# A change to a kernel

A Trainium2 kernel in raw Bass. Each change is traced through the code before it is run; then its result is given, and at the end why.

## The inputs

From the reference program:

~~~python
D_MODEL = 1024
BATCH = 1
SEQ = 512
DEPTH = 1
DILATED_GROUPS = ((128, 1), (512, 4), (2048, 16))
N_ATT_GROUPS = 3
ATT_HEADS_PER_GROUP = 4
ATT_HEAD_DIM = 128
ATT_WIDTH = N_ATT_GROUPS * ATT_HEADS_PER_GROUP * ATT_HEAD_DIM
ATT_OUT_WIDTH = ATT_HEADS_PER_GROUP * ATT_HEAD_DIM
ATT_Q_BLOCK = 128
ROPE_THETA = 500000.0
ROPE_DIMS = ATT_HEAD_DIM // 4
MLSTM_HEADS = 4
MLSTM_WIDTH = D_MODEL
MLSTM_HEAD_DIM = MLSTM_WIDTH // MLSTM_HEADS
MLSTM_CHUNK = 64
CONV_WIDTH = 4
D_FF = ((8 * D_MODEL // 3 + 127) // 128) * 128
RMS_EPS = 1e-6
COL_SIZES = (ATT_WIDTH, ATT_WIDTH, ATT_WIDTH, 2 * MLSTM_WIDTH, MLSTM_WIDTH, MLSTM_WIDTH,
             MLSTM_HEADS, MLSTM_HEADS, D_MODEL, D_MODEL)
IN_WIDTH = 3 * ATT_WIDTH + 4 * MLSTM_WIDTH + 2 * MLSTM_HEADS + 2 * D_MODEL
DEPTH_2 = 2
N_MIXERS = 2
N_HEADS = 16
HEAD_DIM = 64
N_KV_HEADS = 4
GROUP = N_HEADS // N_KV_HEADS
IDX_HEADS = 8
IDX_DIM = 64
TOPK_MAX = 256
Q_BLOCK = 128
ROPE_THETA_2 = 10000.0
CONV_WIDTH_2 = 3
def setup_inputs(seed=0):
    out = dict(first_inputs(seed))
    for name, value in second_inputs(seed + 1).items():
        if name != "x":
            out[name + "_2"] = value
    return out
def setup_inputs(seed=0):
    import zlib
    import numpy as np
    out = dict(_drawn_inputs(seed))
    spreads = {}
    factors = {'conv_b': 8.0,
     'mlstm_i_bias': 64.0,
     'ffn2_post_g': 3.201,
     'norm1_g_2': 6.359,
     'norm2_g_2': 8.0,
     'attn_q_norm_g_2': 8.0,
     'attn_k_norm_g_2': 8.0,
     'idx_k_ln_g_2': 8.0,
     'idx_k_ln_b_2': 8.0}
    for name, (base, spread) in spreads.items():
        noise = np.random.default_rng([zlib.crc32(name.encode()), seed]).standard_normal(out[name].shape)
        drawn = base * np.exp(spread * noise) if base else spread * noise
        out[name] = __import__('jax').numpy.asarray(drawn.astype(out[name].dtype))
    for name, factor in factors.items():
        out[name] = (out[name] * factor).astype(out[name].dtype)
    return out
~~~

## The kernel

This version passes the check below. Parts that the changes do not touch are left out, as marked.

~~~python
from contextlib import ExitStack
import numpy as np
import concourse.bass as bass
from concourse import mybir
F32 = mybir.dt.float32
F32R = mybir.dt.float32r
BF16 = mybir.dt.bfloat16
I32 = mybir.dt.int32
ALU = mybir.AluOpType
ACT = mybir.ActivationFunctionType
AX = mybir.AxisListType
P = 128
T = 512
D = 1024
DK = D // P
FF = 2816
FK = FF // P
EPS = 1e-6
NEG = -3.0e38
MASKED = -1.0e30
NRAW = 4
NSPL = 3
# ... lines 23 to 32 left out
STAGES = [
# ... lines 34 to 48 left out
def constants():
# ... lines 50 to 55 left out
    near, last = np.where(d >= 0, 0.0, MASKED), np.where(d <= 0, 0.0, MASKED)
# ... lines 57 to 75 left out
    turn = np.where(np.arange(32) < 16, -1.0, 1.0)[:, None]
# ... lines 77 to 80 left out
class Tally:
# ... lines 82 to 85 left out
    def tick(self, sem, *event, n=1):
        self.count[sem] += n
        if event:
            self.mark(sem, *event)
        return self.sems[sem], n
    def mark(self, sem, *event):
        assert event not in self.value, event
        self.value[event] = (sem, self.count[sem])
    def at(self, *event):
        return ("pe", 1) if self.known is None else self.known[event]
    def here(self, sem):
        return sem, self.count[sem]
class Waits:
    def __init__(self, engine, sems):
        self.engine, self.sems, self.made = engine, sems, {}
    def wait_ge(self, sem, value):
        if self.made.get(sem, 0) < value:
            self.made[sem] = value
            self.engine.wait_ge(self.sems[sem], value)
class Blank:
    def put(self, *a, **k):
        return self
    then_inc = wait_ge = dma_start = matmul = transpose = activation = put
    tensor_tensor = tensor_scalar = scalar_tensor_tensor = tensor_copy = reciprocal = tensor_reduce = put
    tensor_tensor_scan = max = match_replace = memset = put
class Behind:
    def __init__(self):
        self.work, self.busy, self.order, self.quarter = [], [False] * 8, [5, 6], 0
# ... lines 114 to 118 left out
        self.quarter = self.quarter % 4 + 1
# ... lines 120 to 122 left out
    def finish(self):
        while self.work:
            self.step()
    def bank(self):
        while True:
# ... lines 128 to 130 left out
                    self.order.remove(b)
                    self.order.append(b)
                    return b
# ... lines 134 to 139 stand in the diff
        if slot is None:
            slot = ring[0] % NSPL
            ring[0] += 1
            after = users.get(slot)
            users[slot] = len(out)
        out.append((pieces, nk, n, slot, after))
    def cols(w, c0, n=P, r0=0, nk=DK):
        put([(0, w[r0:r0 + nk * P, c0:c0 + n])], nk, n)
    def second(w, nk, where):
        for half in range(2):
            for e in range(nk // 2):
                tail = e - (nk // 2 - 4) if half and e >= nk // 2 - 4 else None
                pieces = [(0, w[2 * e * P:2 * (e + 1) * P, half * 512:(half + 1) * 512])]
                if tail is None:
                    put(pieces, 2, 512)
                elif tail == 0:
                    after = len(out) - 4 if nk > 8 else len(out) - 5
                    put(pieces, 2, 512, (where, 0), after)
                else:
                    put(pieces, 2, 512, (where, tail), after)
    def swiglu(wg, wu, wd):
# ... lines 161 to 167 stand in the diff
    for hd in range(4):
        for g in range(3):
            for base in (0, 1536, 3072):
                cols(w, base + (4 * g + hd) * P)
    for hd in range(4):
        for which in range(2):
            for c in range(2):
                cols(w, 4608 + (which * 8 + hd * 2 + c) * P)
        for base in (6656, 7680):
# ... lines 177 to 186 left out
    w = A["attn_w_in_2"][0]
    cols(w, 2048, 72)
    for c0 in (1536, 1664, 1792, 1920, 1280, 1408, 1024, 1152):
        cols(w, c0)
# ... lines 191 to 206 stand in the diff
ANGLES, SINES = F2 + 30, F2 + 42
NORMED = {1: 4.0, 2: 1.0, 3: 4.0}
GATED = {4: (0, 0), 5: (0, 1), 6: (1, 0), 7: (1, 1)}
# ... lines 210 to 223 stand in the diff
def vec(m, name, k=0):
    c = COL[name] + k
    return m["VT"][:, c:c + 1]
# ... lines 227 to 253 left out
def prob_part(m, p, e):
    W = (PAIRS[p][0] + 1) * P
# ... lines 256 to 264 left out
def tensor_program(pe, t, m):
    w, at, tick, behind = Waits(pe, t.sems), t.at, t.tick, Behind()
    PS, C, TS, SETS = m["PS"], m["C"], m["TS"], m["SETS"]
    ident, ones = C[:, C_ID:C_ID + P], C[:, C_ONE:C_ONE + P]
    plan, HH, HL = m["plan"], m["HH"], m["HL"]
    at_i = dict(chunk=0, side=0, avt=False, slow=False)
    free = {}
    def clear(b):
        if b in free:
            w.wait_ge(*at(*free[b]))
# ... lines 275 to 290 left out
        free[b] = ("ada mod", a)
# ... lines 292 to 295 left out
    def fm(x, b):
        hi, lo, name = x
        behind.quarter = 0
        i = at_i["chunk"]
        at_i["chunk"] += 1
        nk, wh, wl = plan[i][1], weight_part(m, "WH", i), weight_part(m, "WL", i)
# ... lines 302 to 314 left out
        free[b] = ("ev", i)
        flush_due(i)
        return i
    def turn(r, tb):
        for h in range(2):
            b = tb + 4 * h
            w.wait_ge(*at("y", r, tb, h))
            clear(b)
            for j in range(3):
                pe.transpose(PS[:, b, j * P:(j + 1) * P], m["Y"][:, tb % 2, h, j * P:(j + 1) * P], ident)
            pe.transpose(PS[:, b, 3 * P:4 * P], m["Y"][:, tb % 2, h, 3 * P:4 * P], ident).then_inc(*tick("pe", "tr", r, tb, h))
            free[b] = ("H", r, tb, h)
    def head(r, banks):
        i0 = at_i["chunk"]
        at_i["chunk"] += len(banks)
        def part(c, t0, nt):
            i, n, b, cols = i0 + c, plan[i0 + c][2], banks[c], slice(t0 * P, (t0 + nt) * P)
            wh, wl = weight_part(m, "WH", i), weight_part(m, "WL", i)
# ... lines 333 to 335 left out
            for k in range(DK):
# ... lines 337 to 340 left out
                ins = pe.matmul(PS[0:n, b, cols], wl[:, k, :], HH[:, k, cols], start=False, stop=k == DK - 1)
# ... lines 342 to 346 left out
        for half in range(2):
# ... lines 348 to 357 left out
    def down(r, x, nk):
        hi, lo, name = x
        n, i0 = nk // 2, at_i["chunk"]
        at_i["chunk"] += nk
        behind.finish()
        def piece(e, tb, half):
            i, ts = i0 + half * n + e, slice(tb * P, (tb + 1) * P)
            b, wh, wl = tb + 4 * half, weight_part(m, "WH", i), weight_part(m, "WL", i)
            w.wait_ge(*at("lo", i))
# ... lines 367 to 371 left out
            for j in range(2):
# ... lines 373 to 377 left out
                ins = pe.matmul(PS[:, b, :], hi[:, k, ts], wl[:, j, :], start=False, stop=k == nk - 1)
            return ins
        for half in range(2):
            for e in range(n - 4 * half):
                for tb in range(4):
                    ins = piece(e, tb, half)
                    if e == n - 1:
                        ins.then_inc(*tick("pe", "f", r, 0, tb))
                    elif tb == 3:
                        ins.then_inc(*tick("pe", "mm", i0 + half * n + e))
            if half == 0:
                t.mark("pe", "mm", i0 + n - 1)
        for tb in range(4):
            for e in range(n - 4, n):
                ins = piece(e, tb, 1)
                if e == n - 1:
                    ins.then_inc(*tick("pe", "f", r, 1, tb))
                elif tb == 3:
                    ins.then_inc(*tick("pe", "mm", i0 + n + e))
                if r < 7 and (tb, e) == (2, n - 4):
                    turn(r, 0)
                if r < 7 and (tb, e) == (3, n - 3):
                    turn(r, 1)
        t.mark("pe", "mm", i0 + 2 * n - 1)
        for b in range(8):
            free.pop(b, None)
# ... lines 404 to 409 stand in the diff
        clear(7)
        pe.transpose(PS[:, 7, c0:c0 + n], m["VS"][0:n, g, :], C[0:n, C_ID:C_ID + n]).then_inc(*tick("pe", "vt", g))
        free[7] = ("vec", g)
    def ffn(f, r, between=None):
        head(r, [0, 1, 2])
        for n in range(FK):
            for u in range(2):
                if at_i["chunk"] <= (F1, F2, F3, F4)[f] + 2 * n + u:
# ... lines 418 to 424 stand in the diff
    turn(0, 0)
    turn(0, 1)
    def later_vectors():
        for g in range(1, 4):
            w.wait_ge(*at("vs", g))
        for g in range(1, 4):
            c0, n = SIZES[g]
            ins = pe.transpose(PS[:, 7, c0:c0 + n], m["VS"][0:n, g, :], C[0:n, C_ID:C_ID + n])
        ins.then_inc(*tick("pe", "vt", 3))
        free[7] = ("vec", 3)
# ... lines 435 to 448 left out
        free[b] = ("avt",)
# ... lines 450 to 455 left out
    def to_tokens(i, dst, tok):
        b = yield from behind.bank()
        w.wait_ge(*at("ev", i))
        clear(b)
        for tb in range(3):
            pe.transpose(PS[:, b, tb * P:(tb + 1) * P], dst[:, tb * P:(tb + 1) * P], ident)
        pe.transpose(PS[:, b, 3 * P:4 * P], dst[:, 3 * P:4 * P], ident).then_inc(*tick("pe", "tt", i))
        free[b] = ("tok", i)
# ... lines 464 to 475 left out
    def attention(hd, s, tok):
        while len(tok) < 9:
            yield
        i0 = MIX + 1 + 9 * hd
# ... lines 480 to 483 left out
        for tb in range(4):
            b, k = 2 + tb // 2, max(0, tb - 1) * P
            clear(b)
            ins = pe.matmul(PS[:, b, 256 * (tb % 2):256 * (tb % 2) + 256], SETS[:, s, 0, tb * P:(tb + 1) * P],
                            SETS[:, s, 1, k:k + 256], start=True, stop=True)
        ins.then_inc(*tick("pe", "s near", hd))
        free[2] = free[3] = ("sm near", hd)
        for a in range(4):
            b = (4, 7)[a // 2]
            clear(b)
            for g in (1, 2):
                o = 256 * (a % 2) + P * (g - 1)
                ins = pe.matmul(PS[:, b, o:o + P], SETS[:, s, 2 * g, a * P:(a + 1) * P], SETS[:, s, 2 * g + 1, a * P:(a + 1) * P],
                                start=True, stop=True)
        ins.then_inc(*tick("pe", "s far", hd))
        free[4] = free[7] = ("sm far", hd)
# ... lines 500 to 504 left out
        for tb in range(4):
# ... lines 506 to 508 left out
        free[b] = ("moved read", hd)
# ... lines 510 to 517 left out
        for tb in range(4):
# ... lines 519 to 521 left out
        free[b] = ("back read", hd)
# ... lines 523 to 526 left out
        for n, turn in enumerate(TURNS):
# ... lines 528 to 548 left out
        free[7] = ("at", hd)
# ... lines 550 to 564 left out
        i0 = MIX + 37 + 8 * hd
# ... lines 566 to 570 left out
        free[b] = ("gap", hd, 3)
# ... lines 572 to 586 left out
        for tb in range(4):
# ... lines 588 to 591 left out
        free[b] = ("dn", hd)
# ... lines 593 to 608 left out
        for tb in range(3):
            pe.matmul(PS[:, b, tb:tb + 1], TS[:, 0, tb * P:(tb + 1) * P], ones[:, 0:1], start=True, stop=True)
        pe.matmul(PS[:, b, 3:4], TS[:, 0, 3 * P:4 * P], ones[:, 0:1], start=True, stop=True).then_inc(*tick("pe", "mc", hd))
        free[b] = ("mc read", hd)
# ... lines 613 to 619 left out
        free[b] = ("mrs", hd)
# ... lines 621 to 672 left out
        free[b] = ("turned", *key)
# ... lines 674 to 684 left out
        free[b] = ("ki centred",)
# ... lines 686 to 689 left out
        for tb in range(3):
            pe.transpose(PS[:, b, tb * 8:tb * 8 + 8], x[64:72, tb * P:(tb + 1) * P], C[64:72, C_ID + 64:C_ID + 72])
        pe.transpose(PS[:, b, 24:32], x[64:72, 3 * P:4 * P], C[64:72, C_ID + 64:C_ID + 72]).then_inc(*tick("pe", "wi t"))
        free[b] = ("wi",)
# ... lines 694 to 703 left out
        free[b] = ("ki std",)
# ... lines 705 to 712 left out
        for tb in BLOCKS[1:]:
# ... lines 714 to 731 left out
        for tb in range(4):
# ... lines 733 to 735 left out
        free[7] = ("rq read", c // 4)
# ... lines 737 to 744 left out
        free[b] = ("k std", c)
# ... lines 746 to 756 left out
        for tb in range(3):
            pe.transpose(PS[:, b, tb * P:(tb + 1) * P], x[:, tb * P:(tb + 1) * P], ident)
        pe.transpose(PS[:, b, 3 * P:4 * P], x[:, 3 * P:4 * P], ident).then_inc(*tick("pe", "v t", c))
        free[b] = ("vv", c)
# ... lines 761 to 764 left out
    def scores(p):
        tb, c = pairs[p]
        W = (tb + 1) * P
# ... lines 768 to 779 left out
        tb, c = pairs[p]
# ... lines 781 to 789 left out
        tb, c = pairs[p]
# ... lines 791 to 874 left out
def scalar_program(a, t, m):
    w, at, tick, here, behind = Waits(a, t.sems), t.at, t.tick, t.here, Behind()
    PS, C, TS, SETS, NB, Y = m["PS"], m["C"], m["TS"], m["SETS"], m["NB"], m["Y"]
    X, HH, F16, SM = m["X"], m["HH"], m["F16"], m["SM"]
    eps, plan = C[:, C_EPS:C_EPS + 1], m["plan"]
    at_i = dict(chunk=0, side=0, split=0, avt=False, slow=False)
    def act(out, of, func, *event, **k):
        return a.activation(out, of, func, **k).then_inc(*tick("act", *event))
# ... lines 883 to 898 left out
    def highs(upto):
        while at_i["split"] <= min(upto, CHUNKS - 1):
            j = at_i["split"]
            at_i["split"] += 1
            w.wait_ge(*at("raw", j))
            if plan[j][4] is not None:
                w.wait_ge(*at("mm", plan[j][4]))
            if plan[j][3] == ("D", 0):
                w.wait_ge(*at("values", 31, 1))
            act(weight_part(m, "WH", j), raw_part(m, j), ACT.Copy, "hi", j)
# ... lines 909 to 911 left out
        behind.quarter = 0
# ... lines 913 to 923 left out
    def col(c):
        return NB[:, c:c + 1]
    def square_x(r, tb):
        w.wait_ge(*at("x", r, tb))
        if tb > 1:
            w.wait_ge(*at("tr", r, tb - 2, 1))
        act(Y[:, tb % 2, :, :], X[:, tb, :].rearrange("p (h n) -> p h n", h=2), ACT.Square, accum_out=col(16 + tb))
        w.wait_ge(*here("act"))
        act(col(20 + tb), col(16 + tb), ACT.Sqrt, "xstd", r, tb, bias=eps, scale=1.0 / D)
# ... lines 933 to 940 left out
    def high_turned(r, tb):
        ts = slice(tb * P, (tb + 1) * P)
        for h in range(2):
            w.wait_ge(*at("tr", r, tb, h))
            ps = PS[:, tb + 4 * h, :].rearrange("p (k t) -> p k t", t=P)
            if r and r not in SHIFTED:
                act(HH[:, 4 * h:4 * h + 4, ts], ps, ACT.Copy, "H", r, tb, h, "hi")
                continue
            for j in range(4):
                k, event = 4 * h + j, ("H", r, tb, h, "hi") if j == 3 else ()
                if r:
                    act(HH[:, k, ts], ps[:, j, :], ACT.Identity, *event, bias=shift_column(m, r, k))
                else:
                    act(HH[:, k, ts], ps[:, j, :], ACT.Copy, *event, scale=vec(m, "ffn1_pre_g", k))
    def down(r, nk):
        n, i0 = nk // 2, at_i["chunk"]
# ... lines 957 to 963 left out
        a.activation(col(24), eps, ACT.Sqrt).then_inc(*tick("act"))
# ... lines 965 to 976 left out
        for tb in range(2):
# ... lines 978 to 990 left out
    def ffn(f, r):
        head()
        base = (F1, F2, F3, F4)[f]
        for n in range(FK):
            for u in range(2):
                if at_i["chunk"] <= base + 2 * n + u:
                    fm()
            s = TS[:, n % 2, :]
            w.wait_ge(*at("mm", base + 2 * n))
# ... lines 1000 to 1008 stand in the diff
    square_x(0, 1)
    w.wait_ge(*at("vec", 0))
    high_turned(0, 0)
    highs(0)
# ... lines 1013 to 1021 left out
    def gates():
# ... lines 1023 to 1025 left out
        w.wait_ge(*at("ev", MIX))
        act(nz, TS[0:4, 1, :], ACT.Abs)
        w.wait_ge(*here("act"))
        act(nz, nz, ACT.Exp, scale=-1.0)
        w.wait_ge(*here("act"))
# ... lines 1031 to 1040 left out
    def rope_first(i, dst, tok):
        yield
        e = len(ropes) % 2
        rows = TS[:, 5 + e, :]
        w.wait_ge(*at("ev", i))
# ... lines 1046 to 1048 left out
        a.dma_start(rows[0:16, :], dst[16:32, :]).then_inc(*tick(f"rot{e}", n=16))
# ... lines 1050 to 1086 left out
        near, far = small(m, "near"), small(m, "far")
# ... lines 1088 to 1090 left out
        for tb in range(4):
# ... lines 1092 to 1103 left out
        part = small(m, "part")
# ... lines 1105 to 1110 left out
        for n, turn in enumerate(TURNS):
# ... lines 1112 to 1139 left out
            act(raw_tile(m, len(raws)), PS[:, b, :], ACT.Copy, "ev", i)
# ... lines 1141 to 1204 left out
    first = [SETS[:, 0, 8, :], m["FG"][:, 0:T], m["FG"][:, T:2 * T]]
# ... lines 1206 to 1280 left out
    def indexer():
        while not {("qi", 0), ("qi", 1), ("qi", 2), ("qi", 3), "wi", "ki2"} <= known:
            yield
        rel, last = 0, None
        for tb in BLOCKS[1:]:
            W = (tb + 1) * P
# ... lines 1287 to 1332 left out
    def copied(i, b, key, turned, n=P, scale=1.0):
# ... lines 1334 to 1343 left out
        tb, c = pairs[p]
# ... lines 1345 to 1348 left out
    def turned(p):
        W = (pairs[p][0] + 1) * P
# ... lines 1351 to 1436 left out
def vector_program(v, t, m):
    w, at, tick, here, behind = Waits(v, t.sems), t.at, t.tick, t.here, Behind()
    PS, C, TS, SETS, NB, Y, GP, GN = (m[n] for n in ("PS", "C", "TS", "SETS", "NB", "Y", "GP", "GN"))
    X, HH, HL, F16, SM, VT, MOD, AVT = (m[n] for n in ("X", "HH", "HL", "F16", "SM", "VT", "MOD", "AVT"))
    ident, plan = C[:, C_ID:C_ID + P], m["plan"]
    at_i = dict(chunk=0, side=0, split=0, avt=False, slow=False)
    def tt(out, x, y, op, *event):
        return v.tensor_tensor(out, x, y, op).then_inc(*tick("dve", *event))
# ... lines 1445 to 1450 left out
    def copy(out, x, *event):
        return v.tensor_copy(out, x).then_inc(*tick("dve", *event))
    def recip(out, x, *event):
        return v.reciprocal(out, x).then_inc(*tick("dve", *event))
    def done():
        w.wait_ge(*here("dve"))
# ... lines 1457 to 1473 left out
    def lows(upto):
        while at_i["split"] <= min(upto, CHUNKS - 1):
            j = at_i["split"]
            at_i["split"] += 1
            if j in ON_POOL:
                continue
            w.wait_ge(*at("hi", j))
            tt(weight_part(m, "WL", j), raw_part(m, j), weight_part(m, "WH", j).bitcast(F32), ALU.subtract, "lo", j)
# ... lines 1482 to 1484 left out
        behind.quarter = 0
# ... lines 1486 to 1498 left out
    def low_part(out, of, hi, source, *event):
        w.wait_ge(*at(*source))
        tt(out, of, hi.bitcast(F32), ALU.subtract, *event)
    def col(c):
        return NB[:, c:c + 1]
    def half_x(tb, h):
        return X[:, tb, h * 512:(h + 1) * 512]
    def tiles(r):
        T0, T1, GA = m["T0"], m["T1t"], m["GA"]
        if r in GATED:
            w.wait_ge(*at("gp", r))
            w.wait_ge(*at("t0", r))
            tt(GP[:, :, :], GP[:, :, :], T0[:, :, :], ALU.add)
        if r in SHIFTED:
            w.wait_ge(*at("gn", r))
            w.wait_ge(*at("t1", r))
            w.wait_ge(*at("ga", r))
            stt(GN[:, :, :], GN[:, :, :], 1.0, T1[:, :, :], ALU.add, ALU.add)
            done()
            tt(GN[:, :, :], GN[:, :, :], GA[:, :, :], ALU.mult)
# ... lines 1519 to 1525 left out
        for tb in range(4):
# ... lines 1527 to 1532 left out
    def add(r, tb):
        if r in NORMED:
            w.wait_ge(*at("fs", r, 1, tb))
            tt(PS[:, 4 + tb, :], PS[:, 4 + tb, :], GP[:, 1, :], ALU.mult)
            w.wait_ge(*at("fstd", r, tb))
            recip(col(12 + tb), col(12 + tb))
            done()
            stt(half_x(tb, 0), PS[:, tb, :], col(12 + tb), half_x(tb, 0), ALU.mult, ALU.add)
            stt(half_x(tb, 1), PS[:, 4 + tb, :], col(12 + tb), half_x(tb, 1), ALU.mult, ALU.add, "x", r, tb)
        else:
            w.wait_ge(*at("f", r, 1, tb))
            tt(PS[:, 4 + tb, :], PS[:, 4 + tb, :], GP[:, 1, :], ALU.mult)
            done()
            tt(half_x(tb, 1), half_x(tb, 1), PS[:, 4 + tb, :], ALU.add, "x", r, tb)
    def norm(r, tb):
        w.wait_ge(*at("xstd", r, tb))
        recip(col(20 + tb), col(20 + tb))
        if r in SHIFTED or r in NORMED:
            w.wait_ge(*at("gn", r))
        done()
        for h in range(2):
            if r:
                stt(Y[:, tb % 2, h, :], half_x(tb, h), col(20 + tb), GN[:, h, :], ALU.mult, ALU.mult, "y", r, tb, h)
            else:
                ts1(Y[:, tb % 2, h, :], half_x(tb, h), col(20 + tb), ALU.mult, "y", r, tb, h)
    def low_turned(r, tb):
        ts_ = slice(tb * P, (tb + 1) * P)
        for h in range(2):
            w.wait_ge(*at("H", r, tb, h, "hi"))
            ps = PS[:, tb + 4 * h, :].rearrange("p (k t) -> p k t", t=P)
            if r and r not in SHIFTED:
                tt(HL[:, 4 * h:4 * h + 4, ts_], ps, HH[:, 4 * h:4 * h + 4, ts_].bitcast(F32), ALU.subtract, "H", r, tb, h)
                continue
            for j in range(4):
                k, event = 4 * h + j, ("H", r, tb, h) if j == 3 else ()
                hi = HH[:, k, ts_].bitcast(F32)
                if r:
                    stt(HL[:, k, ts_], ps[:, j, :], shift_column(m, r, k), hi, ALU.add, ALU.subtract, *event)
                else:
                    stt(HL[:, k, ts_], ps[:, j, :], vec(m, "ffn1_pre_g", k), hi, ALU.mult, ALU.subtract, *event)
    def down(r, nk):
        n, i0 = nk // 2, at_i["chunk"]
        at_i["chunk"] += nk
        behind.finish()
        for e in range(n):
            lows(i0 + e + 2)
        for e in range(2):
            if e < n - 4:
                lows(i0 + n + e + 2)
        if n == 4:
            lows(i0 + 2 * n - 1)
        first_half(r)
        for e in range(2, n - 4):
            lows(i0 + n + e + 2)
        lows(i0 + nk + 2)
        if r == 7:
            for tb in range(4):
                add(r, tb)
            return
        for tb in range(2):
            add(r, tb)
            norm(r, tb)
        low_turned(r, 0)
        add(r, 2)
        low_turned(r, 1)
        norm(r, 2)
        add(r, 3)
        norm(r, 3)
        low_turned(r, 2)
        low_turned(r, 3)
    def angles():
# ... lines 1604 to 1634 left out
        w.wait_ge(*at("row", 23))
        ts(m["SIN"], ang, SIN_MAX, -SIN_MAX, ALU.min, ALU.max, "angles")
    def ffn(f, r, between=None):
        head()
        base = (F1, F2, F3, F4)[f]
        for n in range(FK):
            for u in range(2):
                if at_i["chunk"] <= base + 2 * n + u:
                    fm()
# ... lines 1644 to 1649 stand in the diff
            t.mark("dve", "ev", base + 2 * n + 1)
# ... lines 1651 to 1657 stand in the diff
        copy(VT[:, c0:c0 + n], PS[:, 7, c0:c0 + n], "vec", g)
    turn_vectors(0)
    norm(0, 0)
    norm(0, 1)
# ... lines 1662 to 1676 left out
    def gates():
        ig, xf, nz, lf, cb = (TS[0:4, i, :] for i in range(5))
        w.wait_ge(*at("mm", MIX))
# ... lines 1680 to 1740 left out
        near, far, spread = small(m, "near"), small(m, "far"), small(m, "spread")
        moved, part, lowest = small(m, "moved"), small(m, "part"), small(m, "least")
# ... lines 1743 to 1804 left out
        for tb in range(4):
# ... lines 1806 to 1828 left out
        for which in range(2):
# ... lines 1830 to 1839 left out
        i0 = MIX + 37 + 8 * hd
# ... lines 1841 to 1886 left out
        for tb in range(3):
# ... lines 1888 to 1916 left out
    first = [SETS[:, 0, 8, :], m["FG"][:, 0:T], m["FG"][:, T:2 * T]]
# ... lines 1918 to 2015 left out
        for tb in BLOCKS[1:]:
# ... lines 2017 to 2034 left out
        for tb in BLOCKS[1:]:
# ... lines 2036 to 2103 left out
    def probs(p):
        tb, c = pairs[p]
        W = (tb + 1) * P
# ... lines 2107 to 2211 left out
def pool_program(g, t, m):
    w, at, tick, here, behind = Waits(g, t.sems), t.at, t.tick, t.here, Behind()
    TS, A, VS, ADA, ASUM, CA = m["TS"], m["A"], m["VS"], m["ADA"], m["ASUM"], m["CA"]
    at_i = dict(loaded=0)
    def tt(out, x, y, op, *event):
        return g.tensor_tensor(out, x, y, op).then_inc(*tick("pool", *event))
# ... lines 2218 to 2253 left out
        row = 0
# ... lines 2255 to 2280 left out
    at_i.update(chunk=DSA + 3, split=DSA + 5, slow=False)
    plan = m["plan"]
    def lows(upto):
        while at_i["split"] <= upto:
            j = at_i["split"]
            at_i["split"] += 1
            if j in ON_POOL:
                w.wait_ge(*at("hi", j))
                tt(weight_part(m, "WL", j), raw_part(m, j), weight_part(m, "WH", j).bitcast(F32), ALU.subtract, "lo", j)
# ... lines 2290 to 2364 left out
    for tile, n in ((k_tile, 2), (q_tile, 8)):
        for c in range(n):
            fm()
            gen = tile(c, take_x())
            next(gen)
            behind.work.append(gen)
# ... lines 2371 to 2376 stand in the diff
    return ap.rearrange("a j (r c) -> (a j r) c", c=P)
def sync_program(sp, t, m):
    w, at, tick = Waits(sp, t.sems), t.at, t.tick
    A, VS, RAW, plan = m["A"], m["VS"], m["RAW"], m["plan"]
    def load(j):
# ... lines 2382 to 2391 stand in the diff
    def tiles(r):
        if r in NORMED:
            all_tokens("gp", r, m["GP"], A[{1: "ffn1_post_g", 2: "mix_post_g", 3: "ffn2_post_g"}[r]])
        else:
            layer, j = GATED[r]
            c = (2 + 3 * j) * D
            if j == 0:
                w.wait_ge(*at("row", 12 * layer + 5))
            else:
                w.wait_ge(*at("row", 12 * layer + 11))
            all_tokens("gp", r, m["GP"], m["rows"][4 * layer + 2 * j + 1:4 * layer + 2 * j + 2, :])
            all_tokens("t0", r, m["T0"], A["ada_b_2"][layer:layer + 1, c:c + D])
        if r in SHIFTED:
            layer, j = SHIFTED[r]
            c = (1 + 3 * j) * D
            if j == 0:
                w.wait_ge(*at("row", 12 * layer + 3))
            else:
                w.wait_ge(*at("row", 12 * layer + 9))
            w.wait_ge(*at("ada sum", 23))
# ... lines 2412 to 2414 left out
        elif r in NORMED:
            all_tokens("gn", r, m["GN"], A[{1: "mix_pre_g", 2: "ffn2_pre_g"}[r]])
    sp.dma_start(m["C"][:, 0:C_LOW], m["cst"][:, 0:C_LOW]).then_inc(*tick("c", "c", n=16))
    sp.dma_start(m["X"][:, 0, :], A["x"][0, 0:P, :]).then_inc(*tick("x0", "x", 0, 0, n=16))
    sp.dma_start(VS[0:8, 0, :], rows(A["ffn1_pre_g"])).then_inc(*tick("vs0", n=16))
    sp.dma_start(VS[8:16, 0, :], rows(A["c_2"])).then_inc(*tick("vs0", "vs", 0, n=16))
    sp.dma_start(m["X"][:, 1, :], A["x"][0, P:2 * P, :]).then_inc(*tick("x1", "x", 0, 1, n=16))
    load(0)
    load(1)
    sp.dma_start(m["X"][:, 2, :], A["x"][0, 2 * P:3 * P, :]).then_inc(*tick("x2", "x", 0, 2, n=16))
    load(2)
    sp.dma_start(m["X"][:, 3, :], A["x"][0, 3 * P:4 * P, :]).then_inc(*tick("x3", "x", 0, 3, n=16))
    for j in range(3, CHUNKS):
# ... lines 2428 to 2433 left out
        if j == F2 + 49:
            w.wait_ge(*at("y", 2, 3, 1))
            w.wait_ge(*at("U", 1, FK - 1))
            w.wait_ge(*at("angles"))
            tiles(3)
        if j == DOUT + 3:
            w.wait_ge(*at("mask", BLOCKS[3]))
# ... lines 2441 to 2447 stand in the diff
            w.wait_ge(*at("CV", DK - 1))
# ... lines 2449 to 2465 stand in the diff
        base = 16512
        top = [base]
        def at(name, shape, dt, off):
            return nc.alloc_sbuf_tensor_at(name, shape, dt, offset=off)
        def new(name, shape, dt=F32):
# ... lines 2471 to 2476 left out
        mem = {}
        mem["X"] = new("X", [P, 4, D])
        ho = top[0]
# ... lines 2480 to 2486 left out
        def over(name, shape, dt, off):
            mem[name] = at(name, shape, dt, uo + off)
# ... lines 2489 to 2515 left out
        over("SC2", [P, 3 * P], F32, 44288)
        over("SC3", [P, 4 * P], F32, 47488)
        over("SCW", [P, T], F32, 49536)
# ... lines 2519 to 2524 stand in the diff
            over("WH" + name, [P, 4, 2, 512], F32R, hi)
            over("WL" + name, [P, 4, 2, 512], F32R, lo)
        mem["RAWD"] = at("RAWD", [P, NRAW, 2, 512], F32, top[0])
# ... lines 2528 to 2532 left out
        for name, slot in (("T0", 0), ("T1t", 2), ("GP", 4), ("GN", 6)):
# ... lines 2534 to 2547 left out
        mem["AVT"] = new("AVT", [P, 32])
        mem["IB"] = new("IB", [4, 1])
# ... lines 2550 to 2560 stand in the diff
            write(Blank(), count, mem)
        t = Tally(sems, count.value)
# ... lines 2563 to 2597 left out
        extra.append(nc.dram_tensor(name, a.shape, F32, kind="ExternalInput").ap())
# ... lines 2599 to 2602 left out
~~~

## The check

Each version is built for the chip and then run in the instruction-level simulator with its race detector on. The run must end, and the outputs must be finite and agree with the reference within bounds. A version can fail by a data race, a semaphore race, a deadlock, NaN or inf, wrong values, a read of memory that it has not written, or a refusal by the build. The simulator fills memory that was never written with NaN and refuses most reads of bytes that still belong to an earlier tile.

## Change 1, to the kernel above

~~~diff
--- before.py
+++ after.py
@@ -134,6 +134,22 @@
             yield
     def leave(self, b):
         self.busy[b] = False
+PAIRED = FK // 2
+LOADED = ([(mul, i) for i in range(4) for mul in (2, 6, 5, 1)] + [(mul, i) for mul in (2, 5, 1, 6) for i in (4, 5)]
+          + [(4, i) for i in range(6)] + [(3, i) for i in range(6)] + [(7, i) for i in (2, 3, 4, 5, 0, 1)])
+KEPT = [(7, i) for i in range(2, 6)]
+SUMS = {2: 0, 1: 1, 6: 2, 7: 3}
+PLAIN = {5: (0, 1), 3: (1, 1), 4: (1, 0)}
+def steps_of(i):
+    return range(2 * i, min(2 * i + 2, PAIRED))
+def quarter(A, f, half, column):
+    w = A["ffn_w_down_2"][f - 2].rearrange("(j b p) n -> p j b n", b=2, p=P)
+    return w[:, :, half, 512 * column:512 * column + 512]
+def sum_of(A, f, k):
+    return A["sums"][f - 2][k].rearrange("(j p) n -> p j n", p=P)
+def factor(A, f, mul, i):
+    ap = sum_of(A, f, SUMS[mul]) if mul in SUMS else quarter(A, f, *PLAIN[mul])
+    return ap[:, 2 * i:2 * i + len(steps_of(i)), :]
 def weight_chunks(A):
     out, ring, users = [], [0], {}
     def put(pieces, nk, n, slot=None, after=None):
@@ -161,7 +177,16 @@
         for n in range(FK):
             cols(wg, n * P)
             cols(wu, n * P)
-        second(wd, FK, "F")
+        if wd is not None:
+            second(wd, FK, "F")
+    def by_products(f):
+        first = len(out)
+        for mul, i in LOADED:
+            nk = len(steps_of(i))
+            if (mul, i) in KEPT:
+                put([(0, factor(A, f, mul, i))], nk, 512, ("S", KEPT.index((mul, i))), first + LOADED.index((4, 5)))
+            else:
+                put([(0, factor(A, f, mul, i))], nk, 512)
     swiglu(A["ffn1_w_gate"][0], A["ffn1_w_up"][0], A["ffn1_w_down"][0])
     w = A["w_in"][0]
     put([(0, w[:, 8704:8736]), (32, w[:, 8708:8740])], DK, 64)
@@ -191,16 +216,18 @@
     for c in range(8):
         cols(w, c * P)
     second(A["attn_w_out_2"][0], DK, "D")
-    swiglu(A["ffn_w_gate_2"][0], A["ffn_w_up_2"][0], A["ffn_w_down_2"][0])
+    swiglu(A["ffn_w_gate_2"][0], A["ffn_w_up_2"][0], None)
+    by_products(2)
     w = A["conv_w_in_2"][0]
     for n in range(DK):
         for j in (1, 2, 0):
             cols(w, j * D + n * P)
     second(A["conv_w_out_2"][0], DK, "K")
-    swiglu(A["ffn_w_gate_2"][1], A["ffn_w_up_2"][1], A["ffn_w_down_2"][1])
+    swiglu(A["ffn_w_gate_2"][1], A["ffn_w_up_2"][1], None)
+    by_products(3)
     return out
 F1, MIX, BR1, BR2, WOUT, F2, DSA, DOUT, F3, CONV, COUT, F4, CHUNKS = (
-    0, 66, 135, 151, 167, 175, 241, 258, 266, 332, 356, 364, 430)
+    0, 66, 135, 151, 167, 175, 241, 258, 266, 352, 376, 384, 470)
 ON_POOL = range(DSA + 5, DOUT + 2)
 FLUSH = (list(range(F1 + 8, F1 + 40, 7)) + list(range(MIX + 6, BR1 + 1, 7)) + [BR1 + 9, BR2 + 2, BR2 + 9]
          + list(range(F2 + 3, F2 + 40, 7)))
@@ -210,14 +237,30 @@
 SHIFTED = {3: (0, 0), 4: (0, 1), 5: (1, 0), 6: (1, 1)}
 def raw_part(m, j):
     _, nk, n, _, _ = m["plan"][j]
-    return m["RAWD"][:, j % NRAW, :, :] if n == 512 else m["RAW"][:, j % NRAW, 0:nk, 0:n]
+    return m["RAWD"][:, j % NRAW, 0:nk, :] if n == 512 else m["RAW"][:, j % NRAW, 0:nk, 0:n]
 def weight_part(m, part, j):
     _, nk, n, slot, _ = m["plan"][j]
     if n != 512:
         return m[part][:, slot, 0:nk, 0:n]
     if slot in range(NSPL):
-        return m[part + "r"][:, slot, :, :]
-    return m[part + slot[0]][:, slot[1], :, :]
+        return m[part + "r"][:, slot, 0:nk, :]
+    return m[part + slot[0]][:, slot[1], 0:nk, :]
+S2, A21, A11, S3, S1, A12 = 1, 2, 4, 5, 6, 7
+BANK = {2: 0, 4: 0, 1: 2, 7: 2, 6: 4, 5: 6, 3: 6}
+def left(m, mul):
+    U8, HX = m["U8R"], m["HX"]
+    return {2: (U8[:, 3], U8[:, A21]), 6: (U8[:, 0], U8[:, S2]), 5: (HX[:, 0], U8[:, A11]), 1: (HX[:, 1], U8[:, S3]),
+            4: (U8[:, 2], U8[:, S1]), 3: (U8[:, 3], U8[:, A12]), 7: (U8[:, 4], U8[:, 5])}[mul]
+def left_ready(f, mul, j):
+    if mul in (2, 6):
+        return "U", f, j
+    return {5: "near", 1: "near", 4: "later", 3: "later", 7: "last"}[mul], f, j // 2
+def fourth_sum(m, i):
+    return m["U8"][:, 0, 0:1, :] if i == 5 else m["S4"][:, 2 * i:2 * i + 2, :]
+def pair(i):
+    return slice(2 * i, 2 * i + len(steps_of(i)))
+def two_halves(ap):
+    return ap.rearrange("p (b t) -> p b t", b=2)
 def modulation(layer, c):
     row = {1: 0, 2: 1, 4: 2, 5: 3}.get(c // 2)
     return c % 2, None if row is None else 4 * layer + row
@@ -404,6 +447,50 @@
         for tb in range(2):
             for h in range(2):
                 free[tb + 4 * h] = ("H", r, tb, h)
+    def down_by_products(r, f):
+        i0 = at_i["chunk"]
+        at_i["chunk"] += len(LOADED)
+        behind.finish()
+        def piece(mul, i, rows):
+            c = i0 + LOADED.index((mul, i))
+            hi, lo = left(m, mul)
+            wh, wl = weight_part(m, "WH", c), weight_part(m, "WL", c)
+            w.wait_ge(*at("lo", c))
+            for row in rows:
+                b = BANK[mul] + row
+                if i == 0 and mul in (2, 6, 5, 1):
+                    clear(b)
+                elif i == 0:
+                    w.wait_ge(*at({4: "second", 3: "sum", 7: "difference"}[mul], r, row))
+                for e, j in enumerate(steps_of(i)):
+                    ts = slice(row * P, row * P + P)
+                    w.wait_ge(*at(*left_ready(f, mul, j)))
+                    pe.matmul(PS[:, b, :], hi[:, j, ts], wh[:, e, :], start=j == 0 and mul not in (4, 3), stop=False,
+                              skip_group_check=True)
+                    pe.matmul(PS[:, b, :], lo[:, j, ts], wh[:, e, :], start=False, stop=False, skip_group_check=True)
+                    ins = pe.matmul(PS[:, b, :], hi[:, j, ts], wl[:, e, :], start=False, stop=j == PAIRED - 1,
+                                    skip_group_check=True)
+            if rows[-1] == 1:
+                ins.then_inc(*tick("pe", "mm", c))
+                if i == 5:
+                    t.mark("pe", "product", r, mul, 1)
+            elif i == 5:
+                ins.then_inc(*tick("pe", "product", r, mul, rows[-1]))
+        for mul, i in LOADED[:-6]:
+            piece(mul, i, (0, 1))
+        for i in (0, 1):
+            piece(7, i, (0, 1))
+        for i in range(2, 6):
+            piece(7, i, (0,))
+            if r < 7 and i in (3, 5):
+                turn(r, i // 4)
+        for i in range(2, 6):
+            piece(7, i, (1,))
+        for b in range(8):
+            free.pop(b, None)
+        for tb in range(2):
+            for h in range(2):
+                free[tb + 4 * h] = ("H", r, tb, h)
     def turn_vectors(g):
         c0, n = SIZES[g]
         w.wait_ge(*at("vs", g))
@@ -418,7 +505,10 @@
                     fm(h, (2 * n) % 4 + u)
             if between and n == 3:
                 between()
-        down(r + 1, (m["UH"], m["UL"], ("U", f)), FK)
+        if f > 1:
+            down_by_products(r + 1, f)
+        else:
+            down(r + 1, (m["UH"], m["UL"], ("U", f)), FK)
     h = (HH, HL, None)
     w.wait_ge(*at("c"))
     turn_vectors(0)
@@ -1000,9 +1090,76 @@
             if n > 1:
                 w.wait_ge(*at("p", f, n - 2))
             act(s, PS[:, (2 * n) % 4, :], ACT.Silu, "ev", base + 2 * n)
-            w.wait_ge(*at("p", f, n))
-            act(m["UH"][:, n, :], TS[:, 2 + n % 2, :], ACT.Copy, "U", f, "hi", n)
-        down(r + 1, FK)
+            if f < 2:
+                w.wait_ge(*at("p", f, n))
+                act(m["UH"][:, n, :], TS[:, 2 + n % 2, :], ACT.Copy, "U", f, "hi", n)
+            elif n % 2:
+                w.wait_ge(*at("sums", f, n // 2))
+                act(m["U8R"][:, 0:4:3, n // 2, :], m["U8"][:, S2:A21 + 1, n // 2, :], ACT.Copy, "U", f, "hi", n // 2)
+        if f < 2:
+            down(r + 1, FK)
+        else:
+            down_by_products(r + 1, f)
+    def down_by_products(r, f):
+        i0 = at_i["chunk"]
+        at_i["chunk"] += len(LOADED)
+        behind.finish()
+        U8, U8R = m["U8"], m["U8R"]
+        def upto(mul, i):
+            highs(i0 + LOADED.index((mul, i)))
+        def near(i):
+            w.wait_ge(*at("mm", i0 - 1))
+            act(m["HX"][:, :, pair(i), :], U8[:, A11:S3 + 1, pair(i), :], ACT.Copy, "near", f, "hi", i)
+        def later(i):
+            w.wait_ge(*at("mm", i0 + LOADED.index((2, i))))
+            act(U8R[:, 2:4, pair(i), :], U8[:, S1:A12 + 1, pair(i), :], ACT.Copy, "later", f, "hi", i)
+        def last(i):
+            w.wait_ge(*at("fourth", f, i))
+            w.wait_ge(*at("mm", i0 + LOADED.index((5, i))))
+            act(U8R[:, 4, pair(i), :], fourth_sum(m, i), ACT.Copy, "last", f, "hi", i)
+        upto(6, 0)
+        near(0)
+        upto(1, 0)
+        for i in range(1, 4):
+            upto(6, i)
+            near(i)
+            upto(5, i)
+            later(i - 1)
+            upto(1, i)
+        upto(2, 4)
+        near(4)
+        upto(2, 5)
+        near(5)
+        later(3)
+        upto(5, 5)
+        later(4)
+        upto(1, 4)
+        w.wait_ge(*at("tiles", r))
+        w.wait_ge(*at("product", r, 2, 1))
+        for row in range(2):
+            act(m["ADA"][:, row, :], PS[:, row, :], ACT.Copy, "second", r, row)
+        upto(1, 5)
+        later(5)
+        a.activation(col(24), eps, ACT.Sqrt).then_inc(*tick("act"))
+        upto(6, 5)
+        for i in range(6):
+            upto(4, i)
+            last(i)
+        upto(3, 5)
+        w.wait_ge(*at("last", f, 5))
+        highs(i0 + len(LOADED) + 0)
+        if r == 7:
+            return
+        square_x(r, 0)
+        square_x(r, 1)
+        highs(i0 + len(LOADED) + 1)
+        high_turned(r, 0)
+        highs(i0 + len(LOADED) + 2)
+        high_turned(r, 1)
+        square_x(r, 2)
+        square_x(r, 3)
+        high_turned(r, 2)
+        high_turned(r, 3)
     w.wait_ge(*at("c"))
     a.activation(col(24), eps, ACT.Sqrt).then_inc(*tick("act"))
     square_x(0, 0)
@@ -1644,6 +1801,18 @@
             bu, s, p = (2 * n) % 4 + 1, TS[:, n % 2, :], TS[:, 2 + n % 2, :]
             w.wait_ge(*at("ev", base + 2 * n))
             w.wait_ge(*at("mm", base + 2 * n + 1))
+            if f > 1:
+                j, out = n // 2, U8[:, S1:A12 + 1, n // 2, :] if n % 2 else U8[:, A21:A11 + 1:2, n // 2, :]
+                tt(out, two_halves(s), two_halves(PS[:, bu, :]), ALU.mult, "p", f, n)
+                t.mark("dve", "ev", base + 2 * n + 1)
+                if n % 2:
+                    done()
+                    tt(U8[:, S2, j, :], U8[:, S1, j, :], U8[:, A12, j, :], ALU.subtract)
+                    tt(U8[:, S1, j, :], U8[:, S1, j, :], U8[:, A21, j, :], ALU.subtract)
+                    done()
+                    tt(U8[:, S3, j, :], U8[:, A12, j, :], U8[:, S1, j, :], ALU.subtract, "sums", f, j)
+                    low_part(U8R[:, S2:A21 + 1, j, :], U8[:, S2:A21 + 1, j, :], U8R[:, 0:4:3, j, :], ("U", f, "hi", j), "U", f, j)
+                continue
             if n > 1:
                 w.wait_ge(*at("U", f, "hi", n - 2))
             tt(p, s, PS[:, bu, :], ALU.mult, "p", f, n)
@@ -1651,7 +1820,112 @@
             low_part(m["UL"][:, n, :], p, m["UH"][:, n, :], ("U", f, "hi", n), "U", f, n)
             if between and n == 3:
                 between()
-        down(r + 1, FK)
+        if f < 2:
+            down(r + 1, FK)
+        else:
+            down_by_products(r + 1, f)
+    U8, U8R, E = m["U8"], m["U8R"], m["ADA"]
+    def down_by_products(r, f):
+        i0 = at_i["chunk"]
+        at_i["chunk"] += len(LOADED)
+        behind.finish()
+        def upto(mul, i):
+            lows(i0 + LOADED.index((mul, i)))
+        def near(i):
+            w.wait_ge(*at("fourth", f, i))
+            low_part(U8R[:, A11:S3 + 1, pair(i), :], U8[:, A11:S3 + 1, pair(i), :], m["HX"][:, :, pair(i), :],
+                     ("near", f, "hi", i), "near", f, i)
+        def later(i):
+            low_part(U8R[:, S1:A12 + 1, pair(i), :], U8[:, S1:A12 + 1, pair(i), :], U8R[:, 2:4, pair(i), :],
+                     ("later", f, "hi", i), "later", f, i)
+        def scaled(b, h):
+            return tt(PS[:, b, :], PS[:, b, :], GP[:, h, :], ALU.mult)
+        def onto(tb, h, b, *event):
+            tt(half_x(tb, h), half_x(tb, h), PS[:, b, :], ALU.add, *event)
+        upto(6, 0)
+        near(0)
+        upto(1, 0)
+        for i in range(1, 4):
+            upto(6, i)
+            near(i)
+            upto(5, i)
+            later(i - 1)
+            upto(1, i)
+            if i == 1:
+                tiles(r)
+                t.mark("dve", "tiles", r)
+        upto(2, 4)
+        near(4)
+        upto(2, 5)
+        near(5)
+        later(3)
+        upto(5, 5)
+        later(4)
+        upto(1, 5)
+        later(5)
+        w.wait_ge(*at("product", r, 5, 1))
+        for row in range(2):
+            w.wait_ge(*at("second", r, row))
+            tt(E[:, row, :], E[:, row, :], PS[:, 6 + row, :], ALU.add, "sum", r, row)
+        upto(6, 5)
+        w.wait_ge(*at("product", r, 1, 1))
+        done()
+        for row in range(2):
+            tt(E[:, row, :], PS[:, 2 + row, :], E[:, row, :], ALU.subtract, "difference", r, row)
+        upto(4, 1)
+        w.wait_ge(*at("gp", r))
+        w.wait_ge(*at("product", r, 6, 1))
+        done()
+        for row in range(2):
+            tt(PS[:, 4 + row, :], PS[:, 4 + row, :], E[:, row, :], ALU.add, "with six", r, row)
+        done()
+        for row in range(2):
+            scaled(4 + row, 1)
+        done()
+        for row in range(2):
+            onto(row, 1, 4 + row)
+        upto(3, 2)
+        w.wait_ge(*at("product", r, 4, 1))
+        for row in range(2):
+            scaled(row, 0)
+        done()
+        for row in range(2):
+            onto(row, 0, row, "part", r, row, 0)
+        for row in range(2):
+            w.wait_ge(*at("ahead", r, row))
+            onto(2 + row, 0, row)
+        upto(7, 0)
+        w.wait_ge(*at("product", r, 3, 1))
+        for row in range(2):
+            scaled(6 + row, 1)
+        done()
+        for row in range(2):
+            onto(row, 1, 6 + row, "x", r, row)
+        for row in range(2):
+            onto(2 + row, 1, 6 + row, "part", r, 2 + row, 1)
+        lows(i0 + len(LOADED) - 1)
+        def seventh(row):
+            w.wait_ge(*at("product", r, 7, row))
+            scaled(2 + row, 0)
+            done()
+            onto(2 + row, 0, 2 + row, "x", r, 2 + row)
+        if r == 7:
+            seventh(0)
+            seventh(1)
+            return
+        norm(r, 0)
+        norm(r, 1)
+        lows(i0 + len(LOADED) + 0)
+        low_turned(r, 0)
+        lows(i0 + len(LOADED) + 1)
+        low_turned(r, 1)
+        seventh(0)
+        lows(i0 + len(LOADED) + 2)
+        norm(r, 2)
+        seventh(1)
+        norm(r, 3)
+        low_turned(r, 2)
+        low_turned(r, 3)
     def turn_vectors(g):
         c0, n = SIZES[g]
         w.wait_ge(*at("vt", g))
@@ -2371,6 +2645,49 @@
             if (tile, c) == (q_tile, 3):
                 behind.work.append(early())
     behind.finish()
+    for f in (2, 3):
+        make_sums(g, tick, lambda *event: w.wait_ge(*at(*event)), A, f)
+    U8, E, X, GP = m["U8"], m["ADA"], m["X"], m["GP"]
+    def down_by_products(r, f):
+        first = {2: F3, 3: F4}[f] + 2 * FK
+        w.wait_ge(*at("mm", first - 1))
+        w.wait_ge(*at("U", f, PAIRED - 1))
+        for i in range(6):
+            if i == 5:
+                w.wait_ge(*at("mm", first + LOADED.index((6, 0))))
+            tt(fourth_sum(m, i), U8[:, A11, pair(i), :], U8[:, S3, pair(i), :], ALU.subtract, "fourth", f, i)
+        for i in range(6):
+            w.wait_ge(*at("last", f, "hi", i))
+            w.wait_ge(*at("mm", first + LOADED.index((1, i))))
+            tt(m["U8R"][:, S3, pair(i), :], fourth_sum(m, i), m["U8R"][:, A11, pair(i), :].bitcast(F32), ALU.subtract,
+               "last", f, i)
+        for row in range(2):
+            w.wait_ge(*at("with six", r, row))
+            tt(E[:, row, :], E[:, row, :], GP[:, 0, :], ALU.mult)
+            w.wait_ge(*here("pool"))
+            half = X[:, 2 + row, 0:512]
+            tt(half, half, E[:, row, :], ALU.add, "ahead", r, row)
+    down_by_products(5, 2)
+    down_by_products(7, 3)
+def make_sums(g, tick, wait, A, f):
+    def copy(k, ap):
+        g.dma_start(sum_of(A, f, k), ap).then_inc(*tick(f"made{k // 3}", "made", f, k, "copied", n=16))
+    def add(k, ap, *event):
+        g.dma_start(sum_of(A, f, k), ap, accum_op=ALU.add).then_inc(*tick(f"made{k // 3}", "made", f, k, *event, n=16))
+    copy(0, quarter(A, f, 0, 0))
+    copy(3, quarter(A, f, 0, 0))
+    wait("made", f, 0, "copied")
+    add(0, quarter(A, f, 1, 0))
+    wait("made", f, 3, "copied")
+    add(3, quarter(A, f, 0, 1))
+    wait("made", f, 0)
+    copy(1, sum_of(A, f, 0))
+    wait("made", f, 1, "copied")
+    add(1, quarter(A, f, 0, 1))
+    wait("made", f, 1)
+    copy(2, sum_of(A, f, 1))
+    wait("made", f, 2, "copied")
+    add(2, quarter(A, f, 1, 1))
 def rows(ap):
     if len(ap.shape) == 2:
         return ap.rearrange("a (r c) -> (a r) c", c=P)
@@ -2382,10 +2699,13 @@
         pieces, nk, n, _, _ = plan[j]
         if j >= NRAW:
             w.wait_ge(*at("lo", j - NRAW))
+        for f, first in ((2, F3 + 2 * FK), (3, F4 + 2 * FK)):
+            if 0 <= j - first < len(LOADED) and LOADED[j - first][0] in SUMS:
+                w.wait_ge(*at("made", f, SUMS[LOADED[j - first][0]]))
         for e, (c0, ap) in enumerate(pieces):
             k = ap.shape[1]
             out = raw_part(m, j) if n == 512 else RAW[:, j % NRAW, 0:nk, c0:c0 + k]
-            sp.dma_start(out, ap.rearrange("(k p) n -> p k n", p=P)).then_inc(
+            sp.dma_start(out, ap if len(ap.shape) == 3 else ap.rearrange("(k p) n -> p k n", p=P)).then_inc(
                 *tick(f"raw{j % NRAW}", *(("raw", j) if e == len(pieces) - 1 else ()), n=16))
     def all_tokens(name, r, out, row):
         sp.dma_start(out.rearrange("p h n -> p (h n)"), row.to_broadcast([P, D])).then_inc(*tick(name, name, r, n=16))
@@ -2441,7 +2761,7 @@
             tiles(4)
         if j == F3 + 49:
             w.wait_ge(*at("y", 4, 3, 1))
-            w.wait_ge(*at("U", 2, FK - 1))
+            w.wait_ge(*at("U", 2, PAIRED - 1))
             tiles(5)
         if j == COUT + 4:
             w.wait_ge(*at("y", 5, 3, 1))
@@ -2449,17 +2769,20 @@
             tiles(6)
         if j == F4 + 49:
             w.wait_ge(*at("y", 6, 3, 1))
-            w.wait_ge(*at("U", 3, FK - 1))
+            w.wait_ge(*at("U", 3, PAIRED - 1))
             tiles(7)
     def store(event, tb, h, *last):
-        w.wait_ge(*at(event, 7, tb))
+        w.wait_ge(*at(*event))
         sp.dma_start(m["out"][0, tb * P:(tb + 1) * P, h * 512:(h + 1) * 512],
                      m["X"][:, tb, h * 512:(h + 1) * 512]).then_inc(*tick("out", *last, n=16))
-    for tb in range(4):
-        store("x half", tb, 0)
-    for tb in range(3):
-        store("x", tb, 1)
-    store("x", 3, 1, "out")
+    for tb in range(2):
+        store(("part", 7, tb, 0), tb, 0)
+    for tb in range(2):
+        store(("x", 7, tb), tb, 1)
+    for tb in range(2, 4):
+        store(("part", 7, tb, 1), tb, 1)
+    store(("x", 7, 2), 2, 0)
+    store(("x", 7, 3), 3, 0, "out")
     w.wait_ge(*at("out"))
 def build(nc, A, out, cst, cs_tab, fm_tab):
     with ExitStack() as ctx:
@@ -2519,6 +2842,12 @@
         over("PRE", [P, 8, P], F32, 67968)
         over("PTE", [P, 8, P], F32, 72064)
         over("S2", [P, T], F32, 84352)
+        over("U8", [P, 8, PAIRED, 256], F32, 0)
+        over("U8R", [P, 8, PAIRED, 256], F32R, 0)
+        over("WHS", [P, 4, 2, 512], F32R, 0)
+        over("WLS", [P, 4, 2, 512], F32R, 16384)
+        mem["HX"] = at("HX", [P, 2, PAIRED, 256], F32R, ho)
+        mem["S4"] = at("S4", [P, 10, 256], F32, ho + 2 * 4 * PAIRED * 256)
         over("CVH", [P, 8, T], F32R, 0)
         over("CVL", [P, 8, T], F32R, 16384)
         for name, hi, lo in (("F", 0, 45056), ("W", 16384, 32768), ("D", 0, 16384), ("K", 32768, 49152)):
@@ -2550,11 +2879,13 @@
         mem["FB"] = new("FB", [36, 1])
         mem["PS"] = ctx.enter_context(nc.psum_tensor("PS", [P, 8, 512], F32))
         mem["rows"] = nc.dram_tensor("mod_rows", (8, D), F32, kind="Internal").ap()
+        A = dict(A, sums=[[nc.dram_tensor(f"sum{f}{k}", (PAIRED * P, 512), F32, kind="Internal").ap() for k in range(4)]
+                          for f in (2, 3)])
         mem["A"], mem["out"], mem["cst"], mem["cs_tab"], mem["fm_tab"] = A, out, cst, cs_tab, fm_tab
         mem["plan"] = weight_chunks(A)
         assert len(mem["plan"]) == CHUNKS
         names = ["pe", "act", "dve", "pool", "c", "c2", "x0", "x1", "x2", "x3", "vs0", "vs1", "vs2", "vs3", "ib", "cs", "fm", "move", "pos", "out",
-                 "ada0", "ada1", "rot0", "rot1", "row", "gp", "gn", "t0", "t1", "ga"] + [f"raw{i}" for i in range(NRAW)]
+                 "ada0", "ada1", "made0", "made1", "rot0", "rot1", "row", "gp", "gn", "t0", "t1", "ga"] + [f"raw{i}" for i in range(NRAW)]
         sems = {n: ctx.enter_context(nc.semaphore(f"s_{n}")) for n in names}
         count = Tally(sems)
         for write in (sync_program, pool_program, scalar_program, vector_program, tensor_program):
~~~

### Trace

1. Hunks in order.
- Constants: `PAIRED`=11, `LOADED` (16+8+6+6+6=42 chunks), `KEPT`, `SUMS`, `PLAIN`, views of `ffn_w_down_2` and of the new DRAM `sums`.
- Plan: two second FFN down projections become `by_products`; chunk starts move.
- `raw_part`/`weight_part` take `0:nk`; `left`, `BANK`, `fourth_sum` are added.
- PE: `down_by_products`, banks 0-7.
- ACT: new splits, `ADA` rows, new order. DVE: `U8` sums, combination into `X`.
- Pool: `make_sums` on `made0`/`made1`, "fourth", "last", "ahead". Sync: waits on "made", moved U waits, new stores.
- Memory: `U8`, `U8R`, `WHS`, `WLS`, `HX`, `S4`, and the two semaphores.

2. Plan count. `swiglu(...,None)` gives 44, plus 42 is 86. 266+86=352, +24=376, +8=384, +86=470. The assert on `CHUNKS` holds.

3. Bytes. One `U8` slot is 11*256*4=11264, and eight give 90112, the same as the old UH plus UL (2*45056). `HX` is 22528 from `ho` and `S4` adds 10240, ending at 32768, the size of two [8,512] fp32 tiles. The lines placing HH and HL are left out, as is the shape of `ADA`.

4. Do the products give the right values? Even `n` writes token half 0 to slot 2 (c) and half 1 to slot 4 (a). Odd `n` writes d to slot 6 and b to slot 7. Then S2=d-b, S1=d-c, S3=b-d+c, fourth=a-b+d-c. With e0,e1,o0,o1 the weight quarters, the sums are e0+o0, e0+o0+e1, all four, and e0+e1. P2+P4 = c(e0+o0)+(d-c)o0 = c e0+d o0, in bank 0. P5+P3 = a e1+b o1, in bank 6. Half 0, column 1: P6+(P1-P2-P5)+(P5+P3) = c e1+d o1. Half 1, column 0: (P1-P2-P5)+(P2+P4)+P7 = a e0+b o0. All four quarters are right, and each part is scaled by its own GP half once.

5. PSUM. P4 must accumulate on P2 with P2 already saved: PE waits "second", after `act(m["ADA"][:, row, :], PS[:, row, :]...)`. P3 waits "sum", and P7 waits "difference" and starts anew at j=0. No matmul with `start=True` goes to banks 0 or 6 between the two products, so the has_written bits stay set from the first, and `start=False` adds.

6. Overwrites in `U8`. `later(i)` puts hi parts into slots 2 and 3, where A21 lo and hi were, after mm (2,i). `near` lo in place waits "fourth" i, so Pool has read A11 and S3. `last` on ACT waits mm (5,i), and on Pool mm (1,i). `fourth_sum(5)` uses slot 0, j=0, and Pool first waits mm (6,0), chunk index 1. Each order is closed by its wait.

7. `WHS` covers bytes 0-16384 and `WLS` 16384-32768, over slots 0, 1 and part of 2. The last reader there is product 4 (slot 2, ends 33792). The kept chunks carry `after` = (4,5). Slot 0 also holds the fourth sum's tail: ACT waits `at("last", f, 5)` before splitting past index 35, and (7,2) is index 36. DVE writes lo parts only after those hi parts.

8. `HX` and `S4` against the next HH/HL. `high_turned(r,0)` waits "tr", queued on PE after products 5 and 1. `low_turned` waits ACT's H, and ACT had waited Pool's last 5. Closed.

9. Deadlock check. Index 3 reuses the slot of 0 and waits mm 0. Index 5 waits mm 2, which needs near 0, available before it. At index 21 ACT has waited "tiles", which DVE issues after index 7, and product 2 (index 17). DVE at `upto(3,2)` needs hi 32, which waits mm 29, whose lo was made in the same call. "ahead" needs Pool's last 5, which needs ACT's `last(5)` after hi 29, which waits mm 26. Index 42 waits mm 35, fed by DVE `upto(7,0)`, index 40. `turn(r,0)` needs y of row 0, which does not need product 7. No cycle appears.

10. Tiles and stores. Sync loads tiles(5) after U 2,10, which follows every "p", so the TS halves are read out. The last tail load for `X` halves uses "part" and "x" events after both additions to that half. Pool's GP and X accesses sit between "with six" and "ahead". Closed.

11. `make_sums`, f=2, run by hand. copy 0: made0 to 16. copy 3: made1 to 16. Wait made0 16, add 0: 32. Wait made1 16, add 3: made1 32. Wait 32, copy 1: 48. Wait, add 1: 64. Wait, copy 2: 80. Wait, `add(2, quarter(A, f, 1, 1))`: 96. The function ends there, with no wait on 96 and none on made1 32.

12. The loop `for f in (2, 3)` then issues `copy(0, ...)` for f=3 on the same `made0` (to 112) and `copy(3, ...)` on `made1` (to 48). So add 2 of f=2 and copy 0 of f=3 can be in flight on one semaphore. Does a reader wait at the boundary value? Sync does: for product 6 `at("made", f, SUMS[...])` is ("made",2,2), made0 >= 96. For product 7 it is ("made",2,3), made1 >= 32.

13. Can other increments meet those waits? The Trainium skill on DMA says each of up to 16 engines adds its own 1, that DMAs of one queue do not complete in order, and that two in flight on one semaphore can fill each other's count. Ten increments of add 2 and six of copy 0 make 96 while part of the sum is unfinished. Is there a wait between? The f=3 copies go to a different DRAM tensor and need none, and the first f=3 wait, made0 112, comes after the copy is issued. Nothing makes sync pass 96 before Pool issues the copy. In practice sync arrives much later, so values would likely be right, but the order is not established.

14. Does anything else cover it? `vs0` and "out" share increments but are waited only at their total. `raw{j%4}` is reissued after lo j-4, which has waited the earlier load. `made0` lacks such a close at the turn from f=2 to f=3. The accumulates inside one f are each properly preceded by a full wait.

15. Weighing: arithmetic, overlays, PSUM order and progress all hold in the printed lines. The standing fault is the shared `made0` across the two calls, where the wait for 96 can be met by later DMAs. That forecasts a semaphore race report; the remaining doubt is whether the detector treats one Pool queue's completions as ordered.

Verdict before the run: it fails with a semaphore race (chance of passing: 30 in 100).

### Result

The version failed with a semaphore race.

~~~text
SemaphoreRace: SP (I-782) waits for semaphore $122 s_made0 >= 96, which can be met by Pool (I-2380) (incremented it to 48), Pool (I-2382) (incremented it to 64), Pool (I-2384) (incremented it to 80), Pool (I-2386) (incremented it to 96) and also by Pool (I-2380) (incremented it to 48), Pool (I-2382) (incremented it to 64), Pool (I-2384) (incremented it to 80), Pool (I-2386) (incremented it to 96), Pool (I-2387) (incremented it to 112), Pool (I-2390) (incremented it to 128), Pool (I-2394) (incremented it to 144), Pool (I-2396) (incremented it to 160), Pool (I-2398) (incremented it to 176), Pool (I-2400) (incremented it to 192): on hardware the wait may pass after either.
~~~

## Trying a fix

Steps 12 and 13 found it: the 96 that SP I-782 awaits on `s_made0` is completed by `add(2, ...)`, Pool I-2386, while I-2387, to 112, is the next call's unheld `copy(0, ...)`. The unreported `made1` boundary at 32 gets the same closing wait.

~~~diff
--- before.py
+++ after.py
@@ -2689,4 +2689,6 @@
     wait("made", f, 2, "copied")
     add(2, quarter(A, f, 1, 1))
+    wait("made", f, 2)
+    wait("made", f, 3)
 def rows(ap):
     if len(ap.shape) == 2:
~~~

Pool now waits for `made0` 96 and `made1` 32 before issuing any copy for `f` 3, so increments to 112 and 48 come after those the sync waits count. The new waits depend only on transfers already issued, so they add no cycle, and they add no counts or storage. The remaining doubt is a second fault hidden by this one, in the omitted lines or the dense overlays of `U8`; passing is more likely than not. Chance of passing: 77 in 100.

The patched version passed the check.

The run confirms that holding Pool at the end of `make_sums` ends the reported race; the patched version was not run on a chip. The patch cures the fault. It gives up the overlap of the last f=2 accumulate with the first f=3 copies, and after the second call it also holds Pool, where no later copy follows. `wait("made", f, 3)` was not tested alone.

## Why change 1 failed

An increment that a wait did not count is safe when it is ordered after that wait, or after the increments that the wait counted. The f=3 copy was ordered after neither. The ground is in the Trainium skill's page "DMA: Bandwidth & Descriptors": DMAs in flight on one semaphore can fill each other's count. By that page a chip could load an unfinished sum if sync reached its wait while the accumulate was in flight.

Before the change there were no `made` semaphores and no DRAM sums.

The trace in hindsight. The forecast was right. Steps 11 to 13 decided it, and for `made0` they hold: they counted the DMAs of both calls, found no wait between them, and named sync's wait for product 6, which is the wait in the message.

Step 10 is false in its wording. It speaks of a "load" where the code stores, and of "both additions" to each half. The code adds once to column half 0 of rows 0 and 1 and to half 1 of rows 2 and 3, twice to half 1 of rows 0 and 1, and three times (Pool's, then two on DVE) to half 0 of rows 2 and 3. Its conclusion stands, since each store waits for the event of the last addition to its half.

Recounted and agreeing: 42 chunks, `CHUNKS` 470, 22528 + 10240 = 32768 bytes, (6,0) at index 1, (7,2) at index 36, `made1` at 32 and then 48. The algebra of the seven products also comes out as step 4 has it.

Step 3 left the placing of HH and HL and the shape of `ADA` open, as those lines are not printed; step 8 leans on that placing. The patched version passed, so the simulator found no fault there; the pass does not show what those lines hold. Step 15's doubt about one Pool queue is settled by the message for this case: the detector does not take the completions of I-2386 and I-2387 as ordered by that queue.

To carry over. When a change calls a helper twice that issues DMAs on shared semaphores, check, wherever another engine waits at the last count of the first call, that the second call's DMAs are issued ordered after that wait or after the increments that it counts.
